# A change to a kernel

A Trainium2 kernel in Tile. Each change is traced through the code before it is run; then its result is given, and at the end why.

## The inputs

From the reference program:

~~~python
D_MODEL = 1024
BATCH = 1
SEQ = 256
DEPTH = 2
PLE_DIM = 256
EPS = 1e-6
CHUNK = 64
ROPE_THETA = 10000.0
RET_HEADS = 4
RET_DK = 128
RET_DV = 256
RET_QK = RET_HEADS * RET_DK
RET_V = RET_HEADS * RET_DV
GDN_HEADS = 8
GDN_DK = 128
GDN_DV = 128
GDN_QK = GDN_HEADS * GDN_DK
GDN_V = GDN_HEADS * GDN_DV
GDN_CONV_DIM = 2 * GDN_QK + GDN_V
CONV_WIDTH = 4
D_FF = 2816
N_EXPERTS = 8
TOP_K = 2
D_FF_EXPERT = 1408
N_DENSE = (DEPTH + 1) // 2
N_MOE = DEPTH // 2
OFF_RQ = RET_QK
OFF_RK = OFF_RQ + RET_QK
OFF_RV = OFF_RK + RET_V
OFF_RG = OFF_RV + RET_V
OFF_GQKV = OFF_RG + GDN_CONV_DIM
OFF_GZ = OFF_GQKV + GDN_V
OFF_GA = OFF_GZ + GDN_HEADS
OFF_GB = OFF_GA + GDN_HEADS
OFF_MG_RET = OFF_GB + D_MODEL
D_IN = OFF_MG_RET + D_MODEL
SPLIT_IDX = (OFF_RQ, OFF_RK, OFF_RV, OFF_RG, OFF_GQKV, OFF_GZ, OFF_GA, OFF_GB, OFF_MG_RET)
N_MIXERS = 2
N_A_LAYERS = (DEPTH + 1) // 2
N_B_LAYERS = DEPTH // 2
HG_EXPAND = 128
HG_HEADS = D_MODEL // HG_EXPAND
HG_KDIM = HG_EXPAND
HG_CHUNK = 32
def setup_inputs(seed=0):
    out = dict(first_inputs(seed))
    for name, value in second_inputs(seed + 1).items():
        if name != "x":
            out[name + "_2"] = value
    return out
def setup_inputs(seed=0):
    import zlib
    import numpy as np
    out = dict(_drawn_inputs(seed))
    spreads = {}
    factors = {'norm_ple': 8.0}
    for name, (base, spread) in spreads.items():
        noise = np.random.default_rng([zlib.crc32(name.encode()), seed]).standard_normal(out[name].shape)
        drawn = base * np.exp(spread * noise) if base else spread * noise
        out[name] = jnp.asarray(drawn.astype(out[name].dtype))
    for name, factor in factors.items():
        out[name] = (out[name] * factor).astype(out[name].dtype)
    return out
~~~

## The kernel

This version passes the check below. Parts that the changes do not touch are left out, as marked.

~~~python
from contextlib import ExitStack, contextmanager
import concourse.bass as bass
import concourse.tile as tile
from concourse import mybir
from concourse._compat import with_exitstack
F32 = mybir.dt.float32
F32R = mybir.dt.float32r
BF16 = mybir.dt.bfloat16
I32 = mybir.dt.int32
AF = mybir.ActivationFunctionType
OP = mybir.AluOpType
AX = mybir.AxisListType
PSUM = bass.MemoryType.PSUM
T = 256
# ... lines 15 to 20 left out
C_ID, C_M, C_D0, C_D1, C_TRI, C_NEG, C_IOTA = range(7)
NCONST = 7
# ... lines 23 to 28 left out
class Act:
    def __init__(self, kts):
        self.parts = kts
    def __getitem__(self, k):
        return self.parts[k]
ECOLS = ((0, 512), (512, 1024), (1024, DFE))
EROWS = ((0, 4), (4, 8), (8, 11))
class Net:
    def __init__(self, ctx, tc, ins):
        self.tc = tc
        self.nc = tc.nc
        self.i = ins
        self.ctx = ctx
        p = lambda name, bufs, **k: ctx.enter_context(tc.tile_pool(name=name, bufs=bufs, **k))
        self.cp = p("const", 1)
        self.wp = p("wts", 3)
        self.tp = p("tmp", 2)
        self.mm = p("mm", 4, space=PSUM)
        self.sm = p("sm", 4, space=PSUM)
        self.dg = [None, None]
        self.quiet = False
        self.late = 0
        self.fill = []
        self.nload = 0
        self.nsplit = 0
        self.every = 2
# ... lines 55 to 74 stand in the diff
                self.bg.remove(g)
    def settle(self, *gs):
        while any(g in self.bg for g in gs) if gs else self.bg:
            self.tick()
    def A(self, name, dt=F32):
        return self.ap.tile([128, 2048], dt, tag="A", name=name)
    def psm(self, name="pm"):
        return self.mm.tile([128, 512], F32, tag="mm", name=name)
    def pss(self, name="ps"):
        return self.sm.tile([128, 512], F32, tag="sm", name=name)
    def act(self, out, in_, func=AF.Copy, scale=1.0, bias=0.0, **k):
        self.nc.scalar.activation(out, in_, func, scale=scale, bias=bias, **k)
    def tt(self, out, a, b, op):
        self.nc.vector.tensor_tensor(out, a, b, op=op)
    def ts(self, out, a, s1, s2=None, op0=OP.mult, op1=None):
        if op1 is None:
            self.nc.vector.tensor_scalar(out, a, s1, None, op0=op0)
        else:
            self.nc.vector.tensor_scalar(out, a, s1, s2, op0=op0, op1=op1)
    def stt(self, out, a, s, b, op0=OP.mult, op1=OP.mult):
        self.nc.vector.scalar_tensor_tensor(out, a, s, b, op0=op0, op1=op1)
    def mmul(self, out, lhsT, rhs, start=True, stop=True, skip=False):
        self.nc.tensor.matmul(out, lhsT, rhs, start=start, stop=stop, skip_group_check=skip)
    def tr(self, out, in_):
        self.nc.tensor.transpose(out, in_, self.ident)
    def pow(self, out, in_, n, half=None):
        self.nc.gpsimd.tensor_tensor(out, in_, (half if half is not None else self.nhalf)[:, :n], op=OP.pow)
    def setup(self, p):
        nc = self.nc
        i = self.i
        self.cst = self.cp.tile([128, NCONST, 128], F32, name="cst")
        nc.sync.dma_start(self.cst[:, 0, :], i["cst"][:, 0, :])
        self.ident = self.cst[:, C_ID, :]
        self.M = self.cst[:, C_M, :]
# ... lines 109 to 113 left out
        self.u = tuple(self.cp.tile([128, 2048], F32R, name=n) for n in ("uh", "ul"))
    def columns(self, items, new):
# ... lines 116 to 119 left out
            if cur + n > 128:
                rows.append([])
                cur = 0
            rows[-1].append((name, ap, cur, n))
            cur += n
        tiles = []
        for g in rows:
            t = new()
            for name, ap, r0, n in g:
                nc.sync.dma_start(t[r0:r0 + n, :], ap)
            tiles.append(t)
        def finish():
            for g, t in zip(rows, tiles):
                tot = g[-1][2] + g[-1][3]
                ps = self.pss("pscol")
                nc.tensor.transpose(ps[:, :tot], t[:tot, :], self.ident[:tot, :tot])
                c = self.cp.tile([128, tot], F32, name="col_" + g[0][0])
                nc.vector.tensor_copy(c, ps[:, :tot])
                for name, ap, r0, n in g:
# ... lines 139 to 168 stand in the diff
                nc.gpsimd.tensor_tensor(lo[:, :m], src, hi[:, :m].bitcast(F32), op=OP.subtract)
            else:
                self.tt(lo[:, :m], src, hi[:, :m].bitcast(F32), OP.subtract)
            parts += [(hi[:, k * n:(k + 1) * n], lo[:, k * n:(k + 1) * n]) for k in range(ke - k0)]
        self.nsplit += 1
        if self.fill and not self.hold and not self.quiet and self.nsplit % self.every == 0:
            self.fill.pop(0)()
        return parts
    def w3(self, w):
        return w.rearrange("(k p) n -> p k n", p=128)
    def ws_block(self, ps, w, c0, act, k0=0, first=True, last=True, skip=False):
        n = len(w)
        for k in range(n):
            ah, al = act[k0 + k]
            wh, wl = (x[:, c0:c0 + 128] for x in w[k])
            self.mmul(ps, wh, ah, start=first and k == 0, stop=False, skip=skip)
            self.mmul(ps, wh, al, start=False, stop=False, skip=skip)
            self.mmul(ps, wl, ah, start=False, stop=last and k == n - 1, skip=skip)
    def ws(self, view, act, name="pm"):
        w = self.load(view)
        ps = self.psm(name)
# ... lines 190 to 193 left out
    def ts_tile(self, ps, w, act, t, k0=0, first=True, last=True, cut=None, then=None):
        n = len(w)
        for k in range(n):
            if k == cut and then is not None:
                then()
            ah, al = act[k0 + k]
# ... lines 200 to 204 left out
    def tok(self, view, act, name="pt"):
        return self.toks([view], act, [name])[0]
    def toks(self, views, act, names, tile=None):
        if tile is not None:
            tile(0)
        w = [self.load(v) for v in views]
        ps = [self.psm(n) for n in names]
        for t in range(2):
            for k in range(KT):
                if k == self.late and tile is not None and not t:
# ... lines 215 to 223 left out
    def as_act(self, hi, lo):
        h3 = hi.rearrange("p (k t) -> p k t", t=T)
        l3 = lo.rearrange("p (k t) -> p k t", t=T)
        return [(h3[:, k, :], l3[:, k, :]) for k in range(h3.shape[1])]
    def ssq_begin(self):
        self.ss = self.tp.tile([128, 2, 2], F32, tag="ss", name="ss", bufs=3)
    def ssq_add(self, t, c, src):
        junk = self.tp.tile([128, 512], BF16, tag="junk", name="junk", bufs=2)
        self.act(junk, src, AF.Square, scale=1.0 / 32, accum_out=self.ss[:, t, c:c + 1])
    def rms(self, t, diag=True):
        ms = self.tp.tile([128, 1], F32, tag="ms", name="ms", bufs=4)
        rs = self.tp.tile([128, 1], F32, tag="rs", name="rs", bufs=4)
# ... lines 236 to 240 left out
    def diag(self, rs):
        dg = self.tp.tile([128, 128], F32, tag="diag", name="diag", bufs=2)
        self.ts(dg, self.ident, rs)
        return dg
    def norm(self, g, shift=None):
        a = self.as_act(*self.u)
        done = []
        def tile(t):
            if t in done:
                return
            done.append(t)
            dg = self.dg[t]
            tk = slice(t * 128, (t + 1) * 128)
            for j in range(2):
                ps = self.pss("pn")
                for b in range(4):
                    k = 4 * j + b
                    self.mmul(ps[:, b * 128:(b + 1) * 128], self.h[:, t, k * 128:(k + 1) * 128], dg)
                for b in range(4):
                    k = 4 * j + b
                    p = ps[:, b * 128:(b + 1) * 128]
                    uh, ul = a[k][0][:, tk], a[k][1][:, tk]
                    gk = g[:, k:k + 1]
                    if shift is None:
                        self.act(uh, p, AF.Identity, scale=gk)
                        self.stt(ul, p, gk, uh.bitcast(F32), OP.mult, OP.subtract)
                    else:
                        x = self.tp.tile([128, 128], F32, tag="ux", name="ux", bufs=2)
                        if k % 2:
                            self.act(x, p, AF.Identity, scale=gk, bias=shift[:, k:k + 1])
                        else:
                            self.ts(x, p, gk, shift[:, k:k + 1], OP.mult, OP.add)
                        self.act(uh, p, AF.Identity, scale=gk, bias=shift[:, k:k + 1])
                        self.tt(ul, x, uh.bitcast(F32), OP.subtract)
# ... lines 275 to 281 left out
    def out_proj(self, w, a, take, tile=None, nxt=None, late=False):
        kt = w.shape[1]
        ps = [[self.psm("po") for c in range(2)] for t in range(2)]
        for k1 in range(kt % 4 or 4, kt + 1, 4):
            k0 = max(k1 - 4, 0)
            first, last = k0 == 0, k1 == kt
            view = lambda c: self.load(w[:, k0:k1, c * 512:(c + 1) * 512])
            if last:
                self.settle()
                self.quiet = True
            if last or first and tile is not None:
                ws = [view(c) for c in range(2)]
                for t in range(2):
                    if first and tile is not None:
                        tile(t)
                    for c in range(2):
                        then = None
                        if t and c and last and nxt is not None:
                            then = lambda: self.follow(nxt)
                        self.ts_tile(ps[t][c], ws[c], a, t, k0, first, last, 3 if late else 0, then)
# ... lines 302 to 304 left out
            else:
                for c in range(2):
                    x = view(c)
                    for t in range(2):
                        self.ts_tile(ps[t][c], x, a, t, k0, first, False)
                        self.tick()
        self.late = 6 if late else 4
    def follow(self, nxt):
        self.next = nxt()
        self.next[1](0)
    def split_out(self, a, k, ps, scale=None, n=2):
        hi, lo = a
        h = hi[:, k * T:(k + n) * T]
        l = lo[:, k * T:(k + n) * T]
        if scale is None:
# ... lines 320 to 324 left out
    def silu2(self, dst, ps, tag="th"):
        th = self.tp.tile([128, 512], F32, tag=tag, name="th", bufs=2)
# ... lines 327 to 329 left out
    def mixer(self, l, nxt):
# ... lines 331 to 334 left out
        u, tile = self.next
        with self.phase("mix", 2) as mp:
# ... lines 337 to 350 left out
            qkv, st, inv, ga, rets = {}, {}, {}, {}, {}
# ... lines 352 to 354 left out
            def chains():
                yield from wait(4)
                self.gdn_bias()
                for p in range(4):
# ... lines 359 to 361 left out
                    yield from self.gdn_chain(l, p, qkv[p], st)
            def inverses():
                for n in range(2):
                    while 2 * n + 1 not in st:
# ... lines 366 to 368 left out
            def begin(p):
                if p // 2 in inv and p not in begun and p in st:
                    begun[p] = self.invert_begin(st[p][0], *inv[p // 2], p % 2)
            def solve():
                for p in range(4):
# ... lines 374 to 378 left out
                    yield from self.gdn_out(l, st[p], begun[p], lambda: begin(p + 1), sgz, p, ga)
# ... lines 380 to 404 left out
            self.settle(*pre)
            gate(0)
            gate(1)
            self.settle(hg)
# ... lines 409 to 413 left out
            for n in range(8):
                j = n % 4
                if n == 4:
                    for k in (5, 6, 7):
                        gate(k)
                    self.settle()
# ... lines 420 to 433 left out
            self.out_proj(wo, ma, self.residual, nxt=nxt)
    def qk(self, name):
        return self.mp.tile([128, 2, 2, T], F32, tag="qk", name=name, bufs=2)
    def gdn_gates(self, l, u, w, rest):
        nc, mp = self.nc, self.mp
        c0 = 6144 + 768
        ps = [self.psm("pgz") for _ in range(2)]
# ... lines 441 to 444 left out
        if rest is not None:
# ... lines 446 to 454 left out
        self.ts(bt, bt, 0.5, 0.5, OP.mult, OP.add)
# ... lines 456 to 459 left out
        self.ts(s, e, 2.0, None, OP.add)
# ... lines 461 to 463 left out
        self.ts(q, y, 1.0 / 15)
# ... lines 465 to 467 left out
        self.ts(x, x, 0.0, None, OP.max)
# ... lines 469 to 473 left out
    def gdn_bias(self):
# ... lines 475 to 478 left out
        self.mmul(pc[:, 16:24], self.cst[:, C_D0, :], g[:, 0, :], start=True, stop=False)
        self.mmul(pc[:, 16:24], self.cst[:, C_D1, :], g[:, 1, :], start=False, stop=True)
        b = mp.tile([128, 3, 8], F32, name="gbias", tag="gbias")
        self.ts(b[:, 0:3:2, :], pc[:, :16].rearrange("p (t h) -> p t h", t=2), -1.0)
# ... lines 483 to 502 left out
    def gdn_chain(self, l, p, qkv, st):
# ... lines 504 to 518 left out
        self.ts(ms.rearrange("p a b c -> p (a b c)"), pn[:, :8], 4 * EPS, None, OP.add)
# ... lines 520 to 526 left out
        self.ts(fq, r[:, :, 0, :], 128.0 ** -0.5)
# ... lines 528 to 544 left out
        for t in range(2):
            for h in range(2):
                self.tr(pv[:, (t * 2 + h) * 128:(t * 2 + h + 1) * 128], vs[:, h, t * 128:(t + 1) * 128])
# ... lines 548 to 569 left out
        st[p] = U, Q, vt, fq
    def gdn_out(self, l, st, begun, then, sgz, p, ga):
        mp = self.mp
        U, Q, vt, fq = st
# ... lines 574 to 580 left out
        then()
# ... lines 582 to 692 left out
    def ret_head(self, l, hh, rets, out):
# ... lines 694 to 707 left out
        st = mp.tile([128, 2, 6], F32, tag="rst", name="rst", bufs=2)
# ... lines 709 to 711 left out
        for t in range(2):
            nc.vector.bn_stats(st[:, t, :], po[:, t * 256:(t + 1) * 256])
            nc.vector.bn_aggr(mv[:, t, :], st[:, t, :])
        ve = mp.tile([128, 2], F32, tag="rve", name="rve", bufs=2)
        self.ts(ve, mv[:, :, 1], EPS, None, OP.add)
        self.pow(rr, ve, 2)
        self.ts(nm, mv[:, :, 0], -1.0)
# ... lines 719 to 725 left out
        for b in range(2):
            for t in range(2):
                self.tr(pt[:, b * T + t * 128:b * T + (t + 1) * 128], sg[:, t, b * 128:(b + 1) * 128])
# ... lines 729 to 731 left out
    def hidden(self, u, wg, wu, fp, tile):
        hi = fp.tile([128, 22 * T], F32R, tag="fh", name="fh")
        lo = fp.tile([128, 22 * T], F32R, tag="fl", name="fl")
        for j in range(11):
            c = slice(256 * j, 256 * (j + 1))
            if j or tile is None:
                pg = self.ws(wg[:, :, c], u, "pg1")
                if j == 1 and tile is not None:
                    self.turn(fp, m, hi, lo)
# ... lines 741 to 746 left out
            if j or tile is None:
                self.split_out((hi, lo), 2 * j, m)
        return self.as_act(hi, lo)
    def turn(self, fp, m, hi, lo):
        m3 = m.rearrange("p (t d) -> p t d", t=2)
        ps = self.pss("pft")
        for b in range(2):
            for t in range(2):
                self.tr(ps[:, b * T + t * 128:b * T + (t + 1) * 128], m3[:, t, b * 128:(b + 1) * 128])
        self.split_out((hi, lo), 0, ps)
    def ffn(self, l, nxt):
        i = self.i
        u, tile = self.next
        with self.phase("ffn", 0) as fp:
            hid = self.hidden(u, self.w3(i["ffn_w_gate"][0]), self.w3(i["ffn_w_up"][0]), fp, tile)
            self.ssq_begin()
            self.rs = [None, None]
            self.out_proj(self.w3(i["ffn_w_down"][0]), hid, self.residual, nxt=nxt)
    def ple_load(self, l, pool):
        i = self.i
        pt = pool.tile([128, 2, 256], F32, tag="plx", name="plep", bufs=1)
        self.nc.sync.dma_start(pt, i["p"][l][0].rearrange("(t p) d -> p t d", p=128))
        ps = self.pss("pple")
        for b in range(2):
            for t in range(2):
                self.tr(ps[:, b * T + t * 128:b * T + (t + 1) * 128], pt[:, t, b * 128:(b + 1) * 128])
        hl = pool.tile([128, 1024], F32R, tag="plw", name="plw", bufs=1)
        hi, lo = hl[:, :512], hl[:, 512:]
        self.split_out((hi, lo), 0, ps)
        return self.as_act(hi, lo)
    def ple_part(self, l, pool, a, then):
        w = self.load(self.w3(self.i["w_ple"][l]))
# ... lines 779 to 791 stand in the diff
        u, tile = self.next
        out = {}
        def take(t, c, ps):
            if not out:
                self.ssq_begin()
                out["rs"] = [None, None]
            self.rs = out["rs"]
            th = self.tp.tile([128, 512], F32, tag="th", name="th", bufs=2)
            self.act(th, ps, AF.Tanh, scale=0.5)
            self.stt(th, th, 1.0, ple[:, t, c * 512:(c + 1) * 512], OP.add, OP.mult)
            self.residual(t, c, th, final is None)
            if c and final is not None:
                self.renorm(t, final)
        self.out_proj(self.w3(self.i["w_ple_gate"][l]), u, take, tile, nxt, late=final is not None)
    def moe_norm(self, l):
        nc, i = self.nc, self.i
        self.gm = g = self.col["norm_ffn"][:, l * 8:(l + 1) * 8]
        rt = self.cp.tile([128, 8, 8], F32, name="rt")
        nc.sync.dma_start(rt, i["router"][0].rearrange("(k p) e -> p k e", p=128))
        self.uth, self.utl = (x.rearrange("p (t d) -> p t d", t=2) for x in self.u)
        self.lg = self.tp.tile([128, 2, 8], F32, name="lg", tag="lg", bufs=1)
        def tile(t):
            rs, dg = self.rs[t], self.dg[t]
            uf = []
            for j in range(2):
                ps = self.pss("put")
                x = self.tp.tile([128, 512], F32, tag="th", name="uf", bufs=2)
                for b in range(4):
                    k = 4 * j + b
                    uf.append(x[:, b * 128:(b + 1) * 128])
                    self.mmul(ps[:, b * 128:(b + 1) * 128], self.h[:, t, k * 128:(k + 1) * 128], dg)
                for b in range(4):
                    k = 4 * j + b
                    self.act(uf[k], ps[:, b * 128:(b + 1) * 128], AF.Identity, scale=g[:, k:k + 1])
            self.act(self.uth[:, t, :], self.h[:, t, :], AF.Identity, scale=rs)
            self.stt(self.utl[:, t, :], self.h[:, t, :], rs, self.uth[:, t, :].bitcast(F32), OP.mult, OP.subtract)
            def logits():
                pl = self.pss("plog")
                for k in range(KT):
                    self.mmul(pl[:, :8], uf[k], rt[:, k, :], start=k == 0, stop=k == KT - 1)
                nc.vector.tensor_copy(self.lg[:, t, :], pl[:, :8])
                yield
            self.bg.append(logits())
# ... lines 835 to 856 stand in the diff
        for e in range(8):
            wg, wu, wd = (self.w3(self.i[n][0][e]) for n in ("exp_w_gate", "exp_w_up", "exp_w_down"))
            for c0, c1 in ECOLS:
                views += [w[:, k0:k0 + 4, c0:c1] for w in (wg, wu) for k0 in (0, 4)]
# ... lines 861 to 866 stand in the diff
        lg = self.lg
        sel, gate, rank, m, e = (small(n, 2, 8) for n in ("sel", "gate", "rank", "mx", "ex"))
        cmp, eq = small("cmp", 8, 8), small("eq", 8, 8)
        z = small("zz", 2)
        low = self.low8.rearrange("p (a b) -> p a b", b=8)
        for t in range(2):
            f = lg[:, t, None, :].to_broadcast([128, 8, 8])
            x = lg[:, t, :, None].to_broadcast([128, 8, 8])
            self.tt(cmp, f, x, OP.is_gt)
            self.tt(eq, f, x, OP.is_equal)
            self.tt(eq, eq, low, OP.mult)
            self.tt(cmp, cmp, eq, OP.add)
            nc.vector.tensor_reduce(rank[:, t, :], cmp, axis=AX.X, op=OP.add)
            nc.vector.tensor_reduce(m[:, t, 0:1], lg[:, t, :], axis=AX.X, op=OP.max)
            self.ts(m[:, t, 1:2], m[:, t, 0:1], -1.0)
            self.act(e[:, t, :], lg[:, t, :], AF.Exp, bias=m[:, t, 1:2])
        self.ts(sel, rank, 2.0, None, OP.is_lt)
        self.tt(e, e, sel, OP.mult)
        nc.vector.tensor_reduce(z, e, axis=AX.X, op=OP.add)
        nc.vector.reciprocal(z, z)
        for t in range(2):
            self.ts(gate[:, t, :], e[:, t, :], z[:, t:t + 1])
        self.gs = ep.tile([128, 2, 8, 2], F32R, name="gs", tag="gs")
        self.act(self.gs[:, :, :, 0], gate)
        self.tt(self.gs[:, :, :, 1], gate, self.gs[:, :, :, 0].bitcast(F32), OP.subtract)
        pp = self.pss("ppos")
        tri = self.cst[:, C_TRI, :]
        self.mmul(pp[:, 0:8], tri, sel[:, 0, :])
        self.mmul(pp[:, 8:16], self.ones, sel[:, 0, :], start=True, stop=False)
        self.mmul(pp[:, 8:16], tri, sel[:, 1, :], start=False, stop=True)
        self.mmul(pp[:, 16:24], self.ones, sel[:, 0, :], start=True, stop=False)
        self.mmul(pp[:, 16:24], self.ones, sel[:, 1, :], start=False, stop=True)
        pos = small("pos", 3, 8)
        nc.vector.tensor_copy(pos.rearrange("p a b -> p (a b)"), pp[:, :24])
        cm = small("cm", 1)
        nc.vector.tensor_reduce(cm, pos[:, 2, :], axis=AX.X, op=OP.max)
        ci = ep.tile([128, 1], I32, name="ci", tag="ci")
# ... lines 904 to 933 stand in the diff
                for b in range(2):
                    k = 2 * j + b
                    n = 0
# ... lines 937 to 943 stand in the diff
                    self.split_out((xh, xl), k, ps[:, b * T:(b + 1) * T], scale=self.gm[:, k:k + 1], n=1)
            return self.as_act(xh, xl)
        def scatter(q, yh, yl, fuse):
            for t in range(2):
                for c in range(2):
                    if fuse and t and c:
                        self.follow(nxt)
                    ps = self.pss("psc")
# ... lines 952 to 958 stand in the diff
                        self.residual(t, c, ps)
                    else:
                        hp = self.h[:, t, c * 512:(c + 1) * 512]
                        self.tt(hp, ps, hp, OP.add)
        def gated(pg, pu, n):
            m = ep.tile([128, 512], F32, tag="em", name="em", bufs=2)
            self.silu2(m[:, :n], pg[:, :n])
            self.stt(m[:, :n], m[:, :n], 0.5, pu[:, :n])
            return m
        def turn(m, hh, hl, c0, c1):
            n = c1 - c0
            ps = self.pss("pht")
            for k in range(n // 128):
                self.tr(ps[:, k * 128:(k + 1) * 128], m[:, k * 128:(k + 1) * 128])
            ks = slice(c0 // 128, c1 // 128)
            a = hh[:, ks, :].rearrange("p a b -> p (a b)")
# ... lines 975 to 989 stand in the diff
                    hl = ep.tile([128, 11, 128], F32R, tag="hl", name="hl", bufs=1)
                    for c0, c1 in ECOLS:
                        n = c1 - c0
                        pg, pu = self.psm("peg"), self.psm("peu")
                        for ps in (pg, pu):
                            for k0 in (0, 4):
                                w = weight()
                                self.ts_tile(ps[:, :n], w, xa, ee, k0, first=k0 == 0, last=k0 == 4)
                                if after is not None:
                                    after()
                                    after = None
                        m = gated(pg, pu, n)
                        after = lambda m=m, hh=hh, hl=hl, c0=c0, c1=c1: turn(m, hh, hl, c0, c1)
                    ha = [(hh[:, k, :], hl[:, k, :]) for k in range(11)]
                    for c in range(2):
                        ps = self.psm("pey")
                        for k0, k1 in EROWS:
                            w = weight()
                            self.ts_tile(ps, w, ha, 0, k0, first=k0 == 0, last=k1 == 11)
# ... lines 1009 to 1021 stand in the diff
        nc, i = self.nc, self.i
        self.mod = [self.cp.tile([128, 48], F32, name=f"mod{l}") for l in range(2)]
        dp = self.ctx.enter_context(self.tc.tile_pool(name="rows", bufs=1, space=bass.MemoryType.DRAM))
        self.mod_st = st = {}
        self.grow = [[dp.tile([1, D], F32, name=f"grow{l}{n}") for n in range(2)] for l in range(2)]
        def step(l, s, q):
            self.mod_end()
            raw = self.load(i["ada_w"][l][256 * q:256 * (q + 1), 1024 * s:1024 * (s + 1)].rearrange(
                "(k p) n -> p k n", p=128), split=False)
            if q == 0:
                st["acc"] = self.tp.tile([128, 1024], F32, tag="acc", name="acc", bufs=1)
            acc = st["acc"]
            for b in range(2):
                k = 2 * q + b
                if k == 0:
                    self.ts(acc, raw[:, b, :], self.cond[:, k:k + 1])
                else:
                    self.stt(acc, raw[:, b, :], self.cond[:, k:k + 1], acc, OP.mult, OP.add)
            if q == 3:
                st["end"] = lambda: finish(l, s, acc)
        def finish(l, s, acc):
            if s in (2, 5):
                for c in range(2):
                    cs = slice(c * 512, (c + 1) * 512)
                    b, n = (self.tp.tile([1, 512], F32, tag="th", name="grw", bufs=2) for _ in range(2))
# ... lines 1047 to 1060 left out
    def mod_end(self):
        f = self.mod_st.pop("end", None)
        if f is not None:
            f()
    def filled(self, n):
        while len(self.fill) > n:
            self.fill.pop(0)()
# ... lines 1068 to 1088 left out
    def out_norm(self, w, a, G, nxt=None, done=None):
        y = self.A("y").rearrange("p (t d) -> p t d", t=2)
        ssy, ssh = (self.tp.tile([128, 2, 2], F32, tag="ss", name="ss", bufs=3) for _ in range(2))
        self.rs = [None, None]
        def take(t, c, ps):
# ... lines 1094 to 1101 left out
            for n in range(2):
# ... lines 1103 to 1105 left out
                if done is not None:
# ... lines 1107 to 1109 left out
            if done is None:
                self.rs[t] = self.rms(t)
        self.out_proj(w, a, take, None, nxt, late=True)
    def ffn2(self, l, nxt=None, done=None):
        i = self.i
        w = self.w3(i["ffn_w_in"][l])
        u, tile = self.next
        with self.phase("ffn2", 1) as fp:
# ... lines 1118 to 1121 left out
            self.out_norm(self.w3(i["ffn_w_out"][l]), hid, G, nxt, done)
    def hgrn(self, nxt):
# ... lines 1124 to 1127 left out
        u, tile = self.next
        self.hold = True
        with self.phase("hgrn", 6) as hp:
# ... lines 1131 to 1143 left out
            for p in range(4):
# ... lines 1145 to 1148 left out
                self.ts(s, e, 1.0, None, OP.add)
                nc.vector.reciprocal(s, s)
                self.tt(kk[:, 2 * p:2 * p + 2, :].rearrange("p a b -> p (a b)"), e, s, OP.mult)
                for b in range(2):
                    k = 2 * p + b
                    self.ts(lf[:, k, :], s[:, b * T:(b + 1) * T], ilb[:, k:k + 1], lb[:, k:k + 1], OP.mult, OP.add)
# ... lines 1155 to 1167 left out
            ep = bt
            self.act(f2, rl, AF.Exp, scale=-1.0)
            self.act(ep, rl, AF.Exp)
# ... lines 1171 to 1178 left out
            for p in range(4):
# ... lines 1180 to 1183 left out
                if p > 1:
                    self.settle(ch[p - 2])
# ... lines 1186 to 1188 left out
                self.stt(q2, q2, 0.5, v3(ep)[:, 2 * p:2 * p + 2, :].rearrange("p a b -> p (a b)"))
# ... lines 1190 to 1196 left out
            self.out_norm(self.w3(i["hgrn_w_out"][0]), a, G, nxt)
# ... lines 1198 to 1203 left out
    def hgrn_pair(self, p, q, v, sg, kk, E, am, hp, out):
# ... lines 1205 to 1210 left out
        for t in range(2):
            for h in range(2):
                self.tr(pk[:, (2 * t + h) * 128:(2 * t + h + 1) * 128], kk[:, H + h, t * 128:(t + 1) * 128])
        kt = hp.tile([128, 2, 2, 128], F32, tag="hkt", name="hkt", bufs=2)
        self.act(kt.rearrange("p t h d -> p (t h d)"), pk)
# ... lines 1216 to 1230 left out
        for n in range(3):
# ... lines 1232 to 1235 left out
            for h in range(2):
                self.mmul(pkv[:, h * 128:(h + 1) * 128], kt[o:o + 64, t, h, :], v[o:o + 64, t, h, :])
            s = hp.tile([128, 2, 128], F32, tag=f"hS{n}", name=f"hS{n}", bufs=2)
            if n:
                self.tt(s, pkv[:, :256].rearrange("p (a b) -> p a b", b=128), S[n], OP.add)
                for h in range(2):
                    self.ts(s[:, h, :], s[:, h, :], E[:, H + h, n:n + 1])
            else:
                for h in range(2):
                    self.ts(s[:, h, :], pkv[:, h * 128:(h + 1) * 128], E[:, H + h, n:n + 1])
# ... lines 1246 to 1261 left out
    def head_out(self, po, fq, sg, pool, out, p, gains):
        ss = pool.tile([128, 2, 2], F32, tag="hss", name="hss", bufs=2)
        junk = self.tp.tile([128, 512], BF16, tag="junk", name="hjunk", bufs=2)[:, :128]
        for t in range(2):
            for h in range(2):
                n = t * 2 + h
                self.act(junk, po[:, n * 128:(n + 1) * 128], AF.Square, scale=1.0 if fq is None else fq[:, t, h:h + 1],
                         accum_out=ss[:, t, h:h + 1])
        F = pool.tile([128, 2, 2], F32, tag="hF", name="hF", bufs=2)
        self.ts(ss, ss, 1.0 / 128, EPS, OP.mult, OP.add)
        self.pow(F.rearrange("p a b -> p (a b)"), ss.rearrange("p a b -> p (a b)"), 4)
        if fq is not None:
# ... lines 1274 to 1281 left out
        for h in range(2):
            for t in range(2):
                self.tr(pt[:, h * T + t * 128:h * T + (t + 1) * 128], sg[:, t, h, :])
# ... lines 1285 to 1289 left out
    def rope_tables(self):
        nc, i = self.nc, self.i
        pos = i["positions"]
        for _ in range(16):
            yield
        with self.tc.tile_pool(name="rope", bufs=1, reuse_waits="tile") as rp:
            t = lambda n, dt=F32: rp.tile([64, T], dt, tag=n, name=n)
            pi, ang, k, r = t("rpi", I32), t("rang"), t("rk"), t("rr")
            nc.sync.dma_start(pi, bass.AP(tensor=pos.tensor, offset=pos.offset, ap=[[0, 64], [1, T]]))
            nc.vector.tensor_copy(ang, pi)
            inv, sgn = self.rc[0:64, 0:1], self.rc[0:64, 1:2]
            self.ts(ang, ang, inv)
            big = 12582912.0
            self.ts(k, ang, 0.15915494309189535, big, OP.mult, OP.add)
            self.ts(k, k, -big, None, OP.add)
# ... lines 1305 to 1307 left out
            self.ts(r, r, 3.1415925, -3.1415925, OP.min, OP.max)
# ... lines 1309 to 1311 left out
            self.ts(self.rope_s, self.rope_s, sgn)
            self.act(k, r, AF.Abs)
            self.ts(k, k, -1.0, 1.5707963267948966, OP.mult, OP.add)
            self.act(self.rope_c, k, AF.Sin)
    def attention(self, nxt):
# ... lines 1317 to 1320 left out
        u, tile = self.next
        with self.phase("att", 3) as tp:
            G = self.bcast_row(tp, "G", self.grow[1][0])
            out = self.pair("ao")
            mask = tp.tile([128, 3, 384], F32, name="amask")
# ... lines 1326 to 1329 left out
            for p in range(4):
                qk, vs = [], []
                def values():
                    for g in range(3):
                        pv = first[g] if not p and g < 2 else self.tok(vview(g, p), u, "pav")
                        v = tp.tile([128, 2, 256], F32, tag=f"v{g}", name=f"v{g}", bufs=2)
# ... lines 1336 to 1339 left out
                for g in range(3):
                    x = tp.tile([128, 2, 2, T], F32, tag=f"qk{g}", name=f"qk{g}", bufs=2)
                    st = tp.tile([64, 2, T], F32, tag="st", name="st", bufs=1)
                    for n in range(2):
# ... lines 1344 to 1346 left out
                        self.act(st[32 * n:32 * n + 32].rearrange("p a b -> p (a b)"), ps[0:32, :])
                    sw = tp.tile([64, 2, T], F32, tag="sw", name="sw", bufs=1)
                    nc.vector.stream_shuffle(sw.rearrange("p a b -> p (a b)"), st.rearrange("p a b -> p (a b)"), swap)
                    cb = self.rope_c[:, None, :].to_broadcast([64, 2, T])
                    sb = self.rope_s[:, None, :].to_broadcast([64, 2, T])
                    self.tt(st, st, cb, OP.mult)
                    self.tt(sw, sw, sb, OP.mult)
                    for n in range(2):
                        self.tt(x[0:32, n], st[32 * n:32 * n + 32], sw[32 * n:32 * n + 32], OP.add)
                    qk.append(x)
                if att is not None:
                    self.settle(att)
                att = self.att_pair(p, qk, vs, mask, tp, out)
# ... lines 1360 to 1363 left out
            self.out_norm(self.w3(i["attn_w_out"][0]), a, G, nxt)
    def att_pair(self, p, qk, vs, mask, tp, out):
# ... lines 1366 to 1369 left out
        for h in range(2):
            s = tp.tile([128, 3, 384], F32, tag="s", name="s", bufs=2)
# ... lines 1372 to 1378 left out
            m = tp.tile([128, 2], F32, tag="am", name="am", bufs=2)
            z = tp.tile([128, 2], F32, tag="az", name="az", bufs=2)
            dg = tp.tile([128, 2, 128], F32, tag="adg", name="adg", bufs=2)
            for t, (c0, c1) in enumerate(((0, 128), (128, 384))):
                nc.vector.tensor_reduce(m[:, t:t + 1], s[:, :, c0:c1], axis=AX.XY, op=OP.max)
            self.ts(m, m, -scale)
# ... lines 1385 to 1388 left out
            for t in range(2):
                self.ts(dg[:, t, :], self.ident, z[:, t:t + 1])
            sz.append((s, dg))
        for h in range(2):
            s, dg = sz[h]
            pT = tp.tile([128, 3, 384], F32, tag="pT", name="pT", bufs=1)
# ... lines 1395 to 1411 left out
def consts():
# ... lines 1413 to 1422 left out
    c[:, C_IOTA] = i
# ... lines 1424 to 1458 left out
    return {"cst": c, "cst1": c1, "cst2": c2, "cst3": c3, "cst4": c4.reshape(128, 256), "hmask": hm}
def begin(net):
# ... lines 1461 to 1468 left out
    cols = net.columns([(n, r2(i[n])) for n in ("norm_mix", "norm_ffn", "norm_ple", "ret_gn")],
                       lambda: net.tp.tile([128, 512], F32, tag="th", name="colrow", bufs=2)[:, :128])
# ... lines 1471 to 1476 left out
    def loads():
        nc.sync.dma_start(net.cst[:, 1:, :], i["cst"][:, 1:, :])
# ... lines 1479 to 1481 left out
        nc.vector.tensor_copy(net.negb, net.cst[:, C_NEG, :])
# ... lines 1483 to 1496 left out
    def rest(cols):
        for a in net.nea:
            net.act(a, a, AF.Exp)
            net.ts(a, a, -1.0)
# ... lines 1501 to 1503 left out
        net.ts(net.ret_g, col["ret_gn"], 0.5)
        net.gdn_g = cp.tile([128, 2], F32, name="gdn_g")
        net.ts(net.gdn_g, col["gdn_gn"], 0.5)
        net.hg_g = cp.tile([128, 8], F32, name="hg_g")
        net.ts(net.hg_g, col["hgrn_norm_g"], 0.5)
# ... lines 1509 to 1514 left out
        net.ts(net.cond, net.cond, 0.5, 0.5, OP.mult, OP.add)
# ... lines 1516 to 1524 left out
        net.ts(ilb, lb, -1.0, 1.0, OP.mult, OP.add)
        net.lb, net.ilb = lb, ilb
    net.deferred = loads
def network(net, out):
    net.ctx.enter_context(net.tc.manual_schedule(engines={mybir.EngineType.PE}))
# ... lines 1530 to 1538 left out
    net.next = gains("norm_mix", 0)
    for l in range(2):
        net.mixer(l, (lambda: net.moe_norm(l)) if l else lambda: gains("norm_ffn", l))
        with net.tc.tile_pool(name="ple", bufs=1, reuse_waits="tile") as pool:
            if l:
                ple = net.ple_part(l, pool, net.ple_load(l, pool), lambda: net.next[1](1))
                net.moe(l, lambda: gains("norm_ple", l))
            else:
                pa = net.ple_load(l, pool)
                net.ffn(l, lambda: gains("norm_ple", l))
                ple = net.ple_part(l, pool, pa, lambda: net.next[1](1))
# ... lines 1550 to 1587 left out
~~~

## The check

Each version is built for the chip and then run in the instruction-level simulator with its race detector on. The run must end, and the outputs must be finite and agree with the reference within bounds. A version can fail by a data race, a semaphore race, a deadlock, NaN or inf, wrong values, a read of memory that it has not written, or a refusal by the build. The simulator fills memory that was never written with NaN and refuses most reads of bytes that still belong to an earlier tile. Tile gives a tile its slot at its first write; tiles of one tag take their slots in the order in which the code first writes them, while other ready work may be reordered; a deadlock over slots is found when the kernel is built. The race detector takes semaphore waits and drains, with what follows from them, as order. Queue order serves between TensorE's matmuls and transposes, except in the row-tile case below; on another engine it does not order a compute instruction's write after an earlier compute instruction's read, whatever the distance. It also counts as data races, when nothing orders them, two engines on one PSUM bank and 32-partition quadrant, reads included; two matmuls from different row tiles of one tiling mode into one bank and quadrant; and two Pool instructions in which different Q7 cores both read or both write the same 16 partitions, the cores being counted from each operand's start partition. A wait on an engine's compute instruction covers its earlier compute instructions. Most reads of SBUF or PSUM bytes last written under another tensor's name are refused, padding included.

## Change 1, to the kernel above

~~~diff
--- before.py
+++ after.py
@@ -55,20 +55,25 @@
         self.bg = []
         self.pool_lo = False
         self.hold = False
-        self.nx = 0
-        self.slots = []
+        self.raws = [(self.wp, "raw", 3)] * 3
+        self.splits = [(self.wp, 4)] * 2
+        self.apart = False
     @contextmanager
-    def phase(self, name, n, extra=0):
+    def phase(self, name, n):
         tp = self.tc.tile_pool
         with ExitStack() as st:
-            if extra:
-                self.wx = st.enter_context(tp(name=name + "_w", bufs=extra, reuse_waits="tile"))
-            self.nx = extra
             self.php = pool = st.enter_context(tp(name=name, bufs=1, reuse_waits="tile"))
             if n:
                 self.ap = st.enter_context(tp(name=name + "_a", bufs=n, reuse_waits="tile"))
             yield pool
-            self.nx = 0
+    @contextmanager
+    def more_weights(self, nraw, nsplit):
+        with self.tc.tile_pool(name="wx", bufs=1, reuse_waits="tile") as wx:
+            self.raws = self.raws + [(wx, "raw", nraw - 1)] * (nraw - 1) + [(wx, "rawo", 1)]
+            self.splits = self.splits + [(wx, 2 * nsplit)] * nsplit
+            self.nload = self.nsplit = 0
+            yield
+            self.raws, self.splits = self.raws[:3], self.splits[:2]
     def tick(self):
         for g in list(self.bg):
             if next(g, self) is self:
@@ -139,30 +144,28 @@
                     self.col[name] = c[:, r0:r0 + n]
         return finish
     def load(self, view, split=True, eng=None):
-        x = self.fetch(view)
-        return self.parts(*x) if split else x[1]
+        r3 = self.fetch(view)
+        return self.parts(r3) if split else r3
     def fetch(self, view):
         _, kt, n = view.shape
-        if self.slots:
-            slot = self.slots.pop(0)
-        else:
-            slot = self.nload % (2 + self.nx)
+        pool, tag, nb = self.raws[-1 if self.apart else self.nload % len(self.raws)]
+        if not self.apart:
             self.nload += 1
-        pool, nb = (self.wp, 2) if slot < 2 else (self.wx, self.nx)
-        raw = pool.tile([128, 2048], F32, tag="raw", name="raw", bufs=nb + (pool is self.wp))
+        raw = pool.tile([128, 2048], F32, tag=tag, name="raw", bufs=nb)
         r3 = raw[:, :kt * n].rearrange("p (k n) -> p k n", n=n)
         self.nc.sync.dma_start(r3, view)
-        return raw, r3, pool, nb
-    def parts(self, raw, r3, pool, nb):
+        return r3
+    def parts(self, r3):
         nc = self.nc
         _, kt, n = r3.shape
-        r = raw[:, :kt * n]
+        r = r3.rearrange("p k n -> p (k n)")
+        pool, nb = self.splits[self.nsplit % len(self.splits)]
         parts = []
         k1 = (kt + 1) // 2
         for k0, ke in ((0, k1), (k1, kt)):
             src = r[:, k0 * n:ke * n]
-            hi = pool.tile([128, 1024], F32R, tag="whi", name="whi", bufs=2 * nb)
-            lo = pool.tile([128, 1024], F32R, tag="wlo", name="wlo", bufs=2 * nb)
+            hi = pool.tile([128, 1024], F32R, tag="whi", name="whi", bufs=nb)
+            lo = pool.tile([128, 1024], F32R, tag="wlo", name="wlo", bufs=nb)
             m = (ke - k0) * n
             self.act(hi[:, :m], src)
             if self.pool_lo and k0:
@@ -779,13 +782,15 @@
         ple = pool.tile([128, 2, D], F32, name="ple")
         for t in range(2):
             for c in range(2):
+                if l and t and not c:
+                    self.settle()
                 ps = self.psm("pple2")
                 cs = slice(c * 512, (c + 1) * 512)
                 self.ts_tile(ps, [(wh[:, cs], wl[:, cs]) for wh, wl in w], a, t)
                 self.act(ple[:, t, cs], ps, scale=0.5)
-            if not t:
-                self.settle()
-                then()
+                if not t and c == (not l):
+                    self.settle()
+                    then()
         self.settle()
         return ple
     def ple_gate(self, l, ple, nxt, final=None):
@@ -835,22 +840,23 @@
         return None, tile
     def moe(self, l, nxt):
         nc, tc, i = self.nc, self.tc, self.i
-        with self.phase("moe", 4, extra=1) as ep:
+        with self.more_weights(4, 0), self.phase("moe", 4) as ep:
             self.ep = ep
             self.hold = True
             views = self.expert_weights()
-            self.slots = [0] * 5
-            ahead = [self.fetch(v) for v in views[:5]]
+            ahead = [self.fetch(v) for v in views[:len(self.raws) - 1]]
             cnt = self.route()
-            ahead[:2] = [self.parts(*x) for x in ahead[:2]]
+            P = self.chosen(0, self.pos)
             n = nc.values_load(cnt, min_val=0, max_val=T)
             with tc.If(n > 128):
-                self.slots = [2] * len(views)
-                self.experts(128, [self.fetch(views[0])], views)
-            self.slots = [2, 2]
+                self.apart = True
+                pos = ep.tile([128, 3, 8], F32, tag="pos2", name="pos2")
+                self.ts(pos, self.pos, -128.0, None, OP.add)
+                self.experts(self.chosen(0, pos), pos, [], views)
+                self.apart = False
             self.ssq_begin()
             self.rs = [None, None]
-            self.experts(0, ahead, views, nxt)
+            self.experts(P, self.pos, ahead, views, nxt)
             self.hold = False
     def expert_weights(self):
         views = []
@@ -861,6 +867,14 @@
             for c in range(2):
                 views += [wd[:, k0:k1, c * 512:(c + 1) * 512] for k0, k1 in EROWS]
         return views
+    def chosen(self, q, pos):
+        P = self.ep.tile([128, 2, 2, 128], F32R, tag="Po" if self.apart else "P", name="P", bufs=1)
+        for ee in range(2):
+            e = 2 * q + ee
+            for t in range(2):
+                self.ts(P[:, t, ee, :], self.cst[:, C_IOTA, :], pos[:, t, e:e + 1], self.sel[:, t, e:e + 1],
+                        OP.is_equal, OP.mult)
+        return P
     def route(self):
         nc, ep = self.nc, self.ep
         small = lambda name, *s: ep.tile([128] + list(s), F32, tag=name, name=name)
@@ -904,30 +918,21 @@
         nc.vector.tensor_copy(ci, cm)
         self.sel, self.pos = sel, pos
         return ci[0:1, 0:1]
-    def experts(self, s0, ahead, views, nxt=None):
-        nc, tc, ep, i = self.nc, self.tc, self.ep, self.i
-        P = ep.tile([128, 2, 8, 128], F32R, tag="P", name="P")
-        PT = ep.tile([128, 8, T], F32R, tag="PT", name="PT")
-        ps0 = self.pos
-        if s0:
-            ps0 = ep.tile([128, 3, 8], F32, tag="pos2", name="pos2")
-            self.ts(ps0, self.pos, -float(s0), None, OP.add)
-        for e in range(8):
-            for t in range(2):
-                self.ts(P[:, t, e, :], self.cst[:, C_IOTA, :], ps0[:, t, e:e + 1], self.sel[:, t, e:e + 1], OP.is_equal,
-                        OP.mult)
-        for q in range(4):
+    def experts(self, P, pos, ahead, views, nxt=None):
+        nc, tc, ep = self.nc, self.tc, self.ep
+        todo = iter(views[len(ahead):])
+        PT = {}
+        def weight():
+            return self.parts(ahead.pop(0) if ahead else self.fetch(next(todo)))
+        def transposed(q, P):
+            PT[q] = x = ep.tile([128, 2, T], F32R, tag="PT", name="PT", bufs=1)
             ps = self.pss("ppt")
             for e in range(2):
                 for t in range(2):
-                    self.tr(ps[:, e * T + t * 128:e * T + (t + 1) * 128], P[:, t, 2 * q + e, :].bitcast(F32))
-            self.act(PT[:, 2 * q:2 * q + 2, :].rearrange("p a b -> p (a b)"), ps)
+                    self.tr(ps[:, e * T + t * 128:e * T + (t + 1) * 128], P[:, t, e, :].bitcast(F32))
+            self.act(x.rearrange("p a b -> p (a b)"), ps)
         eng = mybir.EngineType
-        todo = iter(views[len(ahead):])
-        def weight():
-            x = ahead.pop(0) if ahead else self.fetch(next(todo))
-            return self.parts(*x) if isinstance(x, tuple) else x
-        def gather(q):
+        def gather(q, P):
             xh, xl = self.pair("x")
             for j in range(4):
                 ps = self.pss("pgat")
@@ -937,7 +942,7 @@
                     for src in (self.uth, self.utl):
                         for t in range(2):
                             self.mmul(ps[:, b * T:(b + 1) * T], src[:, t, k * 128:(k + 1) * 128],
-                                      P[:, t, 2 * q:2 * q + 2, :].rearrange("p a b -> p (a b)"), start=n == 0, stop=n == 3)
+                                      P[:, t, :, :].rearrange("p a b -> p (a b)"), start=n == 0, stop=n == 3)
                             n += 1
                 for b in range(2):
                     k = 2 * j + b
@@ -952,7 +957,7 @@
                     n = 0
                     for y in (yh, yl):
                         for ee in range(2):
-                            self.mmul(ps, PT[:, 2 * q + ee, t * 128:(t + 1) * 128],
+                            self.mmul(ps, PT[q][:, ee, t * 128:(t + 1) * 128],
                                       y[:, ee * 1024 + c * 512:ee * 1024 + (c + 1) * 512], start=n == 0, stop=n == 3)
                             n += 1
                     if fuse:
@@ -975,15 +980,15 @@
             self.act(a, ps[:, :n])
             self.tt(hl[:, ks, :].rearrange("p a b -> p (a b)"), ps[:, :n], a.bitcast(F32), OP.subtract)
         with tc.manual_schedule(engines={eng.PE, eng.SP}):
-            xa = gather(0)
-            after = None
+            xa = gather(0, P)
+            after = lambda P=P: transposed(0, P)
             for q in range(4):
                 yh, yl = self.pair("y")
                 for ee in range(2):
                     e = 2 * q + ee
                     pgs = self.pss("pgs")
                     for t in range(2):
-                        self.mmul(pgs[:, 0:2], P[:, t, e, :], self.gs[:, t, e, :], start=t == 0, stop=t == 1)
+                        self.mmul(pgs[:, 0:2], P[:, t, ee, :], self.gs[:, t, e, :], start=t == 0, stop=t == 1)
                     gc = ep.tile([128, 1], F32, tag="gc", name="gc", bufs=2)
                     nc.vector.tensor_reduce(gc, pgs[:, 0:2], axis=AX.X, op=OP.add)
                     hh = ep.tile([128, 11, 128], F32R, tag="hh", name="hh", bufs=1)
@@ -1009,13 +1014,18 @@
                             if after is not None:
                                 after()
                                 after = None
+                            if ee and q < 3 and c == 0 and k0 == 4:
+                                Pn = self.chosen(q + 1, pos)
                             if ee and q < 3 and c == 0 and k0 == 8:
-                                xa = gather(q + 1)
+                                xa = gather(q + 1, Pn)
                         o = slice(ee * 1024 + c * 512, ee * 1024 + (c + 1) * 512)
                         self.act(yh[:, o], ps, AF.Identity, scale=gc)
                         self.stt(yl[:, o], ps, gc, yh[:, o].bitcast(F32), OP.mult, OP.subtract)
                 if q < 3:
-                    after = lambda q=q, yh=yh, yl=yl: scatter(q, yh, yl, False)
+                    P = Pn
+                    def after(q=q, yh=yh, yl=yl, P=P):
+                        scatter(q, yh, yl, False)
+                        transposed(q + 1, P)
                 else:
                     scatter(q, yh, yl, nxt is not None)
     def modulation(self):
~~~

### Trace

1. Hunks in order.
   - `__init__`, `phase`, `more_weights`: `nx`/`slots` give way to lists `raws`, `splits` and flag `apart`; pool `wx` has tags `raw`, `rawo`.
   - `fetch`/`parts`: these pass only `r3`, and the pool is chosen from the lists.
   - `ple_part`: for nonzero `l`, `then()` comes after t=0, c=0, and a `settle()` is added before t=1.
   - `moe`: six raw tiles fetched ahead, `P` made before the `If`, and `apart` set inside it.
   - `chosen`: per-pair `P` `[128,2,2,128]`, tag `P` or `Po`.
   - `experts`: `PT` per pair in a dict, `transposed`, `gather(q, P)`, `scatter` on `PT[q]`, `chosen(q + 1, pos)` at k0 == 4, new `after`.

2. Slots in `fetch`. `more_weights(4, 0)` gives three `(wp, "raw", 3)`, three `(wx, "raw", 3)` and one `(wx, "rawo", 1)`, seven entries. `ahead` takes `views[:6]` with `nload` 0 to 5: three `wp` tiles and three `wx` tiles, all distinct slots. Does the seventh entry collide with a held one? Inside the `If`, `raws[-1]` is `rawo` and `nload` stays 6. The main pass then fetches view 6 into `rawo`, view 7 into `wp` (needs ahead tile 0 split), and so on. By the call for view 7, `ahead[0]` has been popped and split, so each slot's previous reader comes earlier in the code.

3. Inside the `If`, could the six held raw tiles starve the body? Its fetches use only `rawo`, each followed at once by `parts`, whose readers free the slot. `whi`/`wlo` come from `(wp, 4)`. The removed line `ahead[:2] = [self.parts(*x) ...]` had held split tiles across the block; now none are held. A `parts` call takes two of four `whi` and two of four `wlo`, and its matmuls precede the next but one. No cycle over slots arises.

4. `splits`. `[(wx, 0)] * 0` is empty, so bufs=0 is never used. For `wp`, the old count was `2 * nb` with nb 2, that is 4, the same as now. Raw was `nb + 1` = 3, also the same. `r3.rearrange("p k n -> p (k n)")` regains the contiguous slice. `load(split=False)` returned `x[1]`, which was `r3`, so `step` in `modulation` reads the same shape.

5. Space. Old `wx`: raw 8192 bytes, `whi` 2×4096, `wlo` 2×4096, 24576 in all. New: 4×8192 = 32768. Old `P` and `PT` were 8192 each, 16384. New `P` 2048, `Po` 2048, `PT` 2048, 6144. Sum 40960 before, 38912 after. The moe phase's space shrinks.

6. Trip counts of views. Each expert has 3 column groups × 4 views + 2×3 = 18, so 144. Main: 6 ahead plus `views[6:]`. In the `If`, `ahead` is `[]` and `todo` covers all 144. `len(ahead)` is read before any pop. Counts match.

7. Values of `P`. `chosen(0, pos)` fills ee 0, 1 from columns e = 0, 1. For q=2 it uses e = 4, 5. Every byte of the tile is written over t and ee before `gather`. The `If` version uses `pos - 128` under `pos2`, as before. `apart` is True when its argument is evaluated, so it lands in `Po`, and the main `P`, written before the block, is not overwritten.

8. One buffer of `P`: is `P(q)` still needed when `chosen(q + 1, pos)` rewrites it? Readers are `gather(q)`, the `pgs` matmuls for ee 0 and 1, and `transposed(q, P)`. For q=0 the last runs in `after` behind the first `ts_tile` of ee 0. The `pgs` of ee 1 stands before its weights. The write comes at ee=1, c=0, k0=4, behind all of them in code, and Tile adds the waits from PE to DVE. `gather(1, Pn)` stands one view later, k0=8, so `Pn` exists. At q=3 nothing is made. The q=1 and q=2 trips match.

9. `after`. At the end of trip q, `P = Pn` runs first and the default `P=P` binds the new tile. The call does `scatter(q)` and then `transposed(q + 1, P)`. `PT` has one buffer: `scatter(q)` reads `PT[q]` in four groups before `transposed` takes the slot, whose release asks only for those earlier reads. After trip 3, `scatter(3)` reads `PT[3]`, written in the `after` of trip 3's start. `PT` is always written before read.

10. Shapes and banks. `P[:, t, :, :].rearrange(...)` is 128×256 against `ps[:, b*T:(b+1)*T]`. `PT[q][:, ee, t*128:...]` is 128×128. The transposes fill 512 columns of one `sm` bank, and ScalarE copies it to `x`. `transposed(0)` is a new `sm` tile while a `mm` bank accumulates; these are separate banks, so its start flag clears no open group's bits. The Trainium skill's PSUM page describes that clearing as confined to the 2 KiB bank. `is_equal, mult` writes to SBUF from VectorE with SBUF scalars, as legal as the old form.

11. `ple_part`, l=0: `c == (not l)` is `c == True`, so c=1, the old place; the extra settle is guarded by `l`. For l=1: after t=0, c=0 comes `settle()` (`logits(0)` was already emitted by the `tick()` in `out_proj`), then `then()` makes `tile(1)`. Its two `uf` tiles take tag `th`, bufs 2. Does anything take `th` before `logits(1)`? Only `ts_tile` and the scaled copy into `ple` lie between; then the t=1 settle emits it. `rs[1]` and `dg[1]` stem from the preceding projection. `self.u` is rewritten for t=1 after the mixer's readers. The `w_ple` split tiles stay held, and neither `tile(1)` nor `logits` loads weights, so no slot cycle.

12. Resets. `nload = nsplit = 0` restarts the counts, while `hold` blocks `fill` pops inside `moe`. Afterwards `raws[:3]` and `splits[:2]` restore the lists before `wx` closes. The modulation steps still run in list order. Lines that bound their completion are left out, as are any other callers of `fetch` or `ple_part`.

13. Late reads of `pos` and `sel`: each has its own tag with one allocation in `ep`, so they survive to `chosen(3, pos)`.

14. No fault emerges. The riskiest new access is the single-buffer `P` rewritten mid-trip. It is closed by the placement of `Pn = self.chosen(q + 1, pos)` at k0 == 4, behind the `pgs` matmuls and `transposed`. The small remaining doubt is the left-out callers. The forecast is a pass.

Verdict before the run: it passes the check (chance of passing: 86 in 100).

### Result

The version passed the check.

## Why change 1 passed

A near version deadlocked:

~~~text
DeadlockException: Deadlock detected!
Tile P_11007 (needed by I-11004, BassTileConditionalBlock from kernel.py::851) is waiting for a slot of tag 'P' (without tag= or offset=, a tile's tag is its name) of pool 'moe' (bufs=2); only 1 of that tag's slots is held (by P_10985), but this control-flow block can't start until as many are free as its body uses.
If the tiles on a line above must be live at the same time, raise bufs= for their tag or give some of them another tag.
  line 1594, in kernel: with _tile.TileContext(nc) as tc:
~~~

From that version to this one:

~~~diff
--- before.py
+++ after.py
@@ -869,5 +869,5 @@
         return views
     def chosen(self, q, pos):
-        P = self.ep.tile([128, 2, 2, 128], F32R, tag="P", name="P", bufs=2)
+        P = self.ep.tile([128, 2, 2, 128], F32R, tag="Po" if self.apart else "P", name="P", bufs=1)
         for ee in range(2):
             e = 2 * q + ee
@@ -926,5 +926,5 @@
             return self.parts(ahead.pop(0) if ahead else self.fetch(next(todo)))
         def transposed(q, P):
-            PT[q] = x = ep.tile([128, 2, T], F32R, tag="PT", name="PT", bufs=2)
+            PT[q] = x = ep.tile([128, 2, T], F32R, tag="PT", name="PT", bufs=1)
             ps = self.pss("ppt")
             for e in range(2):
~~~

The riskiest place is the `P` tile made by `P = self.chosen(0, self.pos)` in front of `with tc.If(n > 128):`. It stays live across the block, because the main `experts(P, self.pos, ahead, views, nxt)` reads it afterwards.

The message gives the deciding rule for a tag whose held tile the body does not use: a control-flow block can start only when as many slots of that tag are free as its body uses. The near version used `tag="P"` with `bufs=2` everywhere. The body calls `chosen` for four pairs and so used both slots, while `P_10985` held one. The slot could not be freed before the block, since its readers come after it, hence the deadlock at build time.

Here `tag="Po" if self.apart else "P"` gives the body its own tag. `self.apart = True` precedes every `chosen` call in the block, and `self.apart = False` precedes the main pass. The body therefore asks for no `P` slot.

The raw tiles follow the same pattern: six stay held, and the body fetches only into `rawo`.

`bufs=1` is then enough within a pass. `Pn = self.chosen(q + 1, pos)` at `k0 == 4` stands behind the readers of the old tile: `gather`, both `pgs` groups and `transposed`. `PT` is first written inside `experts`, so none is held at the block.

On a chip. No chip run of this version is shown, and a pass in the simulator leaves that open.

The trace in hindsight. The forecast was right. Steps 7 and 8 decided it: the body's tile lands in `Po`, and the single `P` is rewritten only behind its readers. Step 3 put the starvation question to `raw`, `whi` and `wlo`, but not to `P`, the tile the near version deadlocked on. Step 7 credited `Po` only with keeping the main `P` from being overwritten, not with letting the block start. Step 14 ranked the rewrite as the riskiest place, not the tile held across the `If`.

Step 12 left completion of the modulation steps and other callers to omitted lines; the pass settles those for this run.

To carry over, for a tile moved in front of a `tc.If`, not used in its body and read after it: count for its tag the tiles the block's body uses plus the one held across it; either `bufs` covers the sum or, as here, the body gets its own tag.
